# A change to a kernel

A Trainium2 kernel in Tile. Each change is traced through the code before it is run; then its result is given, and at the end why.

## The inputs

From the reference program:

~~~python
D_MODEL = 1024
BATCH = 1
SEQ = 512
DEPTH = 2
N_META = 16
S5_GROUP = 16
S5_GROUPS = D_MODEL // S5_GROUP
S5_STATE = 64
N_HEADS = 16
HEAD_DIM = D_MODEL // N_HEADS
D_FF = ((8 * D_MODEL + 3 * 256 - 1) // (3 * 256)) * 256
Q_BLOCK = 128
N_A_LAYERS = DEPTH // 2
N_B_LAYERS = DEPTH - N_A_LAYERS
RMS_EPS = 1e-6
DT_MIN = 1e-3
DT_MAX = 1e-1
kernel_name = "s5_yoco_stickbreaking_hybrid"
_drawn_inputs = setup_inputs
def setup_inputs(seed: int = 0) -> dict:
    key = jax.random.key(seed)
    ks = jax.random.split(key, 24)
    f32 = jnp.float32
    G, P, C = S5_GROUPS, S5_STATE, S5_GROUP
    HD = N_HEADS * HEAD_DIM
    x = jax.random.normal(ks[0], (BATCH, SEQ, D_MODEL), f32)
    meta_tokens = jax.random.normal(ks[1], (N_META, D_MODEL), f32)
    norm_mix = 1.0 + 0.02 * jax.random.normal(ks[2], (DEPTH, D_MODEL), f32)
    norm_ffn = 1.0 + 0.02 * jax.random.normal(ks[3], (DEPTH, D_MODEL), f32)
    n_idx = jnp.arange(P, dtype=f32)
    s5_a_re = -0.5 + 0.01 * jax.random.normal(ks[4], (N_A_LAYERS, G, P), f32)
    s5_a_im = math.pi * n_idx + 0.01 * jax.random.normal(ks[5], (N_A_LAYERS, G, P), f32)
    s5_log_dt = jax.random.uniform(ks[6], (N_A_LAYERS, G), f32, math.log(DT_MIN), math.log(DT_MAX))
    s5_b_re = jax.random.normal(ks[7], (N_A_LAYERS, G, P, C), f32) * (2 * C) ** -0.5
    s5_b_im = jax.random.normal(ks[8], (N_A_LAYERS, G, P, C), f32) * (2 * C) ** -0.5
    s5_c_re = jax.random.normal(ks[9], (N_A_LAYERS, G, C, P), f32) * P ** -0.5
    s5_c_im = jax.random.normal(ks[10], (N_A_LAYERS, G, C, P), f32) * P ** -0.5
    s5_d = jax.random.normal(ks[11], (N_A_LAYERS, D_MODEL), f32)
    s5_w_glu = jax.random.normal(ks[12], (N_A_LAYERS, D_MODEL, 2 * D_MODEL), f32) * D_MODEL ** -0.5
    norm_kv = 1.0 + 0.02 * jax.random.normal(ks[13], (D_MODEL,), f32)
    w_kv = jax.random.normal(ks[14], (D_MODEL, 2 * HD), f32) * D_MODEL ** -0.5
    w_q = jax.random.normal(ks[15], (N_B_LAYERS, D_MODEL, HD), f32) * D_MODEL ** -0.5
    w_o = jax.random.normal(ks[16], (N_B_LAYERS, HD, D_MODEL), f32) * HD ** -0.5
    w_ffn_in = jax.random.normal(ks[17], (DEPTH, D_MODEL, 2 * D_FF), f32) * D_MODEL ** -0.5
    w_ffn_out = jax.random.normal(ks[18], (DEPTH, D_FF, D_MODEL), f32) * D_FF ** -0.5
    norm_final = 1.0 + 0.02 * jax.random.normal(ks[19], (D_MODEL,), f32)
    return {"x": x, "meta_tokens": meta_tokens, "norm_mix": norm_mix, "norm_ffn": norm_ffn,
            "s5_a_re": s5_a_re, "s5_a_im": s5_a_im, "s5_log_dt": s5_log_dt,
            "s5_b_re": s5_b_re, "s5_b_im": s5_b_im, "s5_c_re": s5_c_re, "s5_c_im": s5_c_im,
            "s5_d": s5_d, "s5_w_glu": s5_w_glu, "norm_kv": norm_kv, "w_kv": w_kv,
            "w_q": w_q, "w_o": w_o, "w_ffn_in": w_ffn_in, "w_ffn_out": w_ffn_out,
            "norm_final": norm_final}
def setup_inputs(seed=0):
    import zlib
    import numpy as np
    out = dict(_drawn_inputs(seed))
    spreads = {}
    factors = {'norm_mix': 5.137,
     'norm_ffn': 2.989,
     's5_a_re': 8.0,
     'norm_kv': 4.878,
     'norm_final': 2.846}
    for name, (base, spread) in spreads.items():
        noise = np.random.default_rng([zlib.crc32(name.encode()), seed]).standard_normal(out[name].shape)
        drawn = base * np.exp(spread * noise) if base else spread * noise
        out[name] = __import__('jax').numpy.asarray(drawn.astype(out[name].dtype))
    for name, factor in factors.items():
        out[name] = (out[name] * factor).astype(out[name].dtype)
    return out
~~~

## The kernel

This version passes the check below. Parts that the changes do not touch are left out, as marked.

~~~python
import math
from contextlib import ExitStack
import numpy as np
import concourse.bass as bass
import concourse.tile as tile
from concourse import mybir
from concourse._compat import with_exitstack
F32 = mybir.dt.float32
F32R = mybir.dt.float32r
BF16 = mybir.dt.bfloat16
I32 = mybir.dt.int32
ACTF = mybir.ActivationFunctionType
ALU = mybir.AluOpType
PSUM = bass.MemoryType.PSUM
DRAM = bass.MemoryType.DRAM
D = 1024
KD = D // 128
NTOK = 528
NREAL = 512
T = 8
NCH = NTOK // T
NG = 64
NPAIR = NG // 2
NST = 64
# ... lines 25 to 30 stand in the diff
FILLS = {3: (3, 3), 4: (5, 4), 5: (4, 4), 6: (5, 5), 7: (2, 3), 8: (2, 4), 9: (2, 5)}
N1F = len(GLU1)
PAIRS = (6, 0, 4, 1, 3, 2, 5, 7)
HD = 64
DFF = 2816
KF = DFF // 128
EPS = 1e-6
# ... lines 38 to 43 stand in the diff
    nc = tc.nc
    pe, dve, act, pool, sp = nc.tensor, nc.vector, nc.scalar, nc.gpsimd, nc.sync
    base = ctx.enter_context(tc.tile_pool(name="base", bufs=1))
    raw_p = ctx.enter_context(tc.tile_pool(name="wraw", bufs=3))
    wh_p = ctx.enter_context(tc.tile_pool(name="wh", bufs=3))
    wl_p = ctx.enter_context(tc.tile_pool(name="wl", bufs=3))
    rs_p = ctx.enter_context(tc.tile_pool(name="rs", bufs=1))
    x_p = ctx.enter_context(tc.tile_pool(name="xs", bufs=1))
    dram = ctx.enter_context(tc.tile_pool(name="dram", bufs=1, space=DRAM))
    h = [base.tile([128, NTOK], F32, tag=f"h{k}", name=f"h{k}") for k in range(KD)]
    gv = base.tile([128, 7, KD], F32, tag="gv", name="gv")
    ident = base.tile([128, 128], F32, tag="ident", name="ident")
# ... lines 56 to 111 stand in the diff
            kk = k0 + k
            if k == split_at and k > 0:
                w_split(state["use"] - 1 + AHEAD)
            terms = list(enumerate(((wh, xh), (wh, xl), (wl, xh))))
            order = [(j, c) for j in terms for c in cols]
            if by_bank and k == 0:
                order.sort(key=lambda t: t[1])
            for (j, (w, x)), (pc, c0, n) in order:
                pe.matmul(ps[pc][:, 0:n], lhsT=w[:, k, :], rhs=x[kk][:, c0:c0 + n],
                          start=(first and k == 0 and j == 0), stop=(last and k == nk - 1 and j == 2))
            yield
    def mm_tile(ps, xh, xl, cols, first=True, last=True):
        for _ in mm_steps([ps[:, 0], ps[:, 1]], xh, xl, cols, first, last):
            pass
    COLS_A = [(0, 0, 264), (1, 264, 264)]
    def x_tiles(n, lo=0, hi=KD, pre="x"):
        a = [x_p.tile([128, n], F32R, tag=f"{pre}h{k}", name=f"xh{k}") for k in range(lo, hi)]
        b = [x_p.tile([128, n], F32R, tag=f"{pre}l{k}", name=f"xl{k}") for k in range(lo, hi)]
        return a, b
    def split_x(k, xh, xl, n, gain):
        if gain is None:
            act.activation(out=xh[k], in_=h[k][:, 0:n], func=ACTF.Copy)
            dve.tensor_tensor(out=xl[k], in0=h[k][:, 0:n], in1=xh[k], op=ALU.subtract)
        else:
# ... lines 136 to 141 stand in the diff
            e.tensor_tensor(out=ssq, in0=h[k][:, 0:n], in1=h[k][:, 0:n], op=ALU.mult)
        else:
            sq = rs_p.tile([128, NTOK], F32, tag="sq", name="sq")
            e.tensor_tensor(out=sq[:, 0:n], in0=h[k][:, 0:n], in1=h[k][:, 0:n], op=ALU.mult)
            e.tensor_tensor(out=ssq, in0=ssq, in1=sq[:, 0:n], op=ALU.add)
    def new_ssq(n):
        t = rs_p.tile([128, NTOK], F32, tag="ssq", name="ssq")
        return t[:, 0:n]
    def make_rstd(ps, ssq, n, tmp, mid=None):
        m = n // 2
# ... lines 152 to 158 stand in the diff
        act.preload_act_table_set("natural_log_exp_and_others")
        act.activation(out=t, in_=v, func=ACTF.Ln)
        act.activation(out=rn, in_=t, func=ACTF.Exp, scale=-0.5)
        if mid:
            mid()
        dve.tensor_tensor(out=t, in0=rn, in1=rn, op=ALU.mult)
        dve.tensor_tensor(out=t, in0=t, in1=v, op=ALU.mult)
        dve.tensor_scalar(out=t, in0=t, scalar1=-0.5, scalar2=1.5, op0=ALU.mult, op1=ALU.add)
        dve.tensor_tensor(out=rn, in0=rn, in1=t, op=ALU.mult)
        return r
    sp.dma_start(out=gv, in_=gvec)
    dve.memset(ones, 1.0)
    dve.memset(epsc, EPS)
    act.preload_act_table_set("trig_and_small")
    with ExitStack() as s5x:
        s5 = s5x.enter_context(tc.tile_pool(name="s5", bufs=1))
        psum = s5x.enter_context(tc.tile_pool(name="psA", bufs=3, space=PSUM))
        pstg = s5x.enter_context(tc.tile_pool(name="psS", bufs=1, space=PSUM))
        def bank2(name):
            return psum.tile([128, 2, 512], F32, tag="b2", name=name)
        def bank1(name):
            return pstg.tile([128, 512], F32, tag=name, name=name)
        ct = s5.tile([128, NPAIR, NCH], F32, tag="ct", name="ct")
        st = s5.tile([128, NPAIR, NCH], F32, tag="st", name="st")
# ... lines 183 to 189 left out
        phx = s5.tile([128, NCH, 24], I32, tag="parts", name="phx")
# ... lines 191 to 194 left out
        io1 = s5x.enter_context(tc.tile_pool(name="io1", bufs=1))
# ... lines 196 to 200 left out
        opd, uu, ett_, oo, stg, vps, ysbs, es, es_b = {}, {}, {}, {}, {}, {}, {}, {}, {}
# ... lines 202 to 211 left out
        def e_stage(o):
# ... lines 213 to 222 left out
            ta = io1.tile([128, 4, n, CH], F32, tag="ta", name="ta")
            tb = io1.tile([128, 4, n, CH], F32, tag="tb", name="tb")
# ... lines 225 to 267 left out
        with tc.tile_pool(name="init", bufs=1) as ini:
# ... lines 269 to 284 left out
                sq = ini.tile([128, 8, NCH], F32, tag=f"sq{j}", name="sq")
# ... lines 286 to 470 left out
        oc = s5x.enter_context(tc.tile_pool(name="oct", bufs=1))
        oc2 = s5x.enter_context(tc.tile_pool(name="oct2", bufs=2))
        oc3 = s5x.enter_context(tc.tile_pool(name="oct3", bufs=3))
# ... lines 474 to 489 left out
            ot = oc3.tile([128, 8, n, CH], F32, tag="ot", name="ot")
            to = oc.tile([128, 8, n, CH], F32, tag="to", name="to")
# ... lines 492 to 570 left out
        def glu1():
            prev = None
            def evac():
                j = len(part)
                if j in (0, 2):
                    t = rs_p.tile([128, 2, 264], F32, tag=("sq", "rstd")[j // 2], name="part")
                elif j < 6:
                    t = x_p.tile([128, 2, 264], F32, tag={1: "sh0", 3: "sl0", 4: "sh1", 5: "sl1"}[j], name="part")
                elif j < 9:
                    if j == 6:
                        big.append(s5.tile([128, 3, 2, 264], F32, tag="parts", name="parts"))
# ... lines 582 to 606 left out
        for i in range(0, KD + 3):
# ... lines 608 to 637 left out
            elif 0 <= b - 1 < KD:
# ... lines 639 to 645 left out
            if inb:
                z_out(b)
            if ina:
                v_mm(a)
            fill(fl[1])
            if i == 2:
# ... lines 652 to 658 stand in the diff
            if j_ == KD - 1:
                pv = [bank1("sb"), bank1("sc")]
                mm_tile(pg, zh, zl, COLS_A)
                act.activation(out=sg, in_=pg[:, :, 0:264], func=ACTF.Sigmoid)
                for _ in mm_steps(pv, zh, zl, COLS_A):
# ... lines 664 to 673 stand in the diff
                mm_tile(pg, zh, zl, COLS_A)
                if 2 * f + 1 < N1F:
                    dve.tensor_tensor(out=part[2 * f + 1], in0=part[2 * f + 1], in1=pg[:, :, 0:264], op=ALU.add)
                    act.activation(out=sg, in_=part[2 * f + 1], func=ACTF.Sigmoid)
                    dve.tensor_tensor(out=part[2 * f], in0=part[2 * f], in1=pv[:, :, 0:264], op=ALU.add)
                    dve.tensor_tensor(out=sg, in0=sg, in1=part[2 * f], op=ALU.mult)
                elif 2 * f < N1F:
                    act.activation(out=sg, in_=pg[:, :, 0:264], func=ACTF.Sigmoid)
                    dve.tensor_tensor(out=part[2 * f], in0=part[2 * f], in1=pv[:, :, 0:264], op=ALU.add)
                    dve.tensor_tensor(out=sg, in0=sg, in1=part[2 * f], op=ALU.mult)
                else:
# ... lines 685 to 754 stand in the diff
        qk = ax.enter_context(tc.tile_pool(name="qk", bufs=2))
        pj = ax.enter_context(tc.tile_pool(name="pj", bufs=3, space=PSUM))
        pz = ax.enter_context(tc.tile_pool(name="pz", bufs=2, space=PSUM))
        pw = ax.enter_context(tc.tile_pool(name="pw", bufs=2, space=PSUM))
        pp = ax.enter_context(tc.tile_pool(name="pp", bufs=1, space=PSUM))
        def bank(pool_, tag):
            return pool_.tile([128, 512], F32, tag=tag, name=tag)
        keep = ac.tile([128, 128], F32, tag="keep", name="keep")
        hide = rs_p.tile([128, NTOK], F32, tag="sq", name="hide")
        sp.dma_start(out=keep, in_=c_mask[0])
        pool.memset(hide[:, 128:512], 0.0)
        sp.dma_start(out=hide[:, 0:128], in_=c_mask[1])
        qlz = [[ac.tile([128, NREAL], F32R, tag=f"qlz{e}{j}", name="qlz") for e in range(2)] for j in range(2)]
        vm = [ac.tile([128, 2, 128], F32R, tag=f"vm{j}", name="vm") for j in range(2)]
# ... lines 769 to 774 left out
        for j in range(1, 4):
            th, tl = (ac.tile([128, 2, NREAL], F32R, tag=f"{t}{j}", name=f"{t}{j}") for t in ("xqh", "xql"))
            xqh += [th[:, k] for k in range(2)]
            xql += [tl[:, k] for k in range(2)]
        of = [ac.tile([128, NREAL], F32, tag=f"of{k}", name=f"of{k}") for k in range(KD)]
        khl, qhh, ql, vhl = {}, {}, {}, {}
        later, now = [], [0]
        rb = []
        def scaled(ps, src_ps):
            dve.tensor_tensor(out=ps[:, 0:264], in0=src_ps[0][:, 0:264], in1=rb[0][:, 0:264], op=ALU.mult)
            dve.tensor_tensor(out=ps[:, 264:528], in0=src_ps[1][:, 0:264], in1=rb[0][:, 264:528], op=ALU.mult)
        def hold(it):
            next(it)
            for _ in it:
                yield
        def split_q(lo, hi):
            for k in range(lo, hi):
                split_x(k, xqh, xql, NREAL, G_MIX1)
        def proj_k(hp):
            ps = [bank(pj, "pj"), bank(pj, "pj")]
            it = hold(mm_steps(ps, kvh, kvl, COLS_A, split_at=5, by_bank=hp > 0))
            if not rb:
                for _ in range(5):
                    next(it)
# ... lines 799 to 805 stand in the diff
            scaled(kf, ps)
            def piece(hh_):
                t = qk.tile([128, NTOK], F32R, tag=f"k{hh_}", name=f"k{hh_}")
                a, b = 64 * hh_, 64 - 64 * hh_
                act.activation(out=t[a:a + 64], in_=kf[a:a + 64], func=ACTF.Copy)
                dve.tensor_tensor(out=t[b:b + 64], in0=kf[a:a + 64], in1=t[a:a + 64], op=ALU.subtract)
                khl[2 * hp + hh_] = t
            for hh_ in range(2):
                later.append((now[0] + (1 + 2 * hh_ if hp else 5), lambda hh_=hh_: piece(hh_)))
            yield
        def proj_q(hp):
            ps = bank(pj, "pj")
            yield from hold(mm_steps([ps], xqh, xql, [(0, 0, NREAL)], split_at=1))
            qf = ac.tile([128, NTOK], F32, tag="kf", name="qf")[:, 0:NREAL]
            dve.scalar_tensor_tensor(out=qf, in0=ps, scalar=0.125, in1=rb[0][:, 0:NREAL], op0=ALU.mult, op1=ALU.mult)
            def piece(hh_):
                th = qk.tile([128, NREAL], F32R, tag=f"qh{hh_}", name=f"qh{hh_}")
# ... lines 823 to 825 left out
                tl = qlz[hp % 2][hh_]
# ... lines 827 to 841 left out
            vf = ac.tile([128, NTOK], F32, tag="kf" if hp else "ob", name="vf")
# ... lines 843 to 865 left out
        def att_z(hd, i):
# ... lines 867 to 874 left out
            ga = ac.tile([128, n], F32, tag=f"ga{i}", name=f"ga{i}")
# ... lines 876 to 883 left out
            elif i == 1:
                scan(0, 400, 1.0)
                last = units.pop((hd, "last"))
# ... lines 887 to 898 left out
        def att_t(hd, gi):
# ... lines 900 to 926 left out
            tl = ac.tile([128, off], F32R, tag=f"wl{gi}", name="wtl")
# ... lines 928 to 930 left out
        def att_pv(hd):
            hp, hh_ = divmod(hd, 2)
            ps = bank(pp, "pv")
            t, m = vhl[hp]
            seq = [(kt, i) for kt in (3, 2, 1, 0, 4) for i in range(1 if kt == 4 else 2)]
# ... lines 936 to 939 left out
            ob = ac.tile([128, NTOK], F32, tag="ob", name="ob")[0:64, 0:NREAL]
            act.activation(out=ob, in_=ps[64:128], func=ACTF.Copy)
            dve.tensor_tensor(out=of[hp][64 * hh_:64 * hh_ + 64], in0=ps[0:64], in1=ob, op=ALU.add)
        def micro(w):
            ev = {}
            def put(hd, zs, ts, pv):
                for i, s_ in enumerate(zs):
                    ev.setdefault(s_, []).append(lambda i=i: att_z(hd, i))
                for g, s_ in enumerate(ts):
                    ev.setdefault(s_, []).append(lambda g=g: att_t(hd, g))
                if pv is not None:
                    ev.setdefault(pv, []).append(lambda: att_pv(hd))
# ... lines 952 to 969 left out
        def o_mm(wd, ps, k):
            wh, wl = wd[0]
            for j, (w, x) in enumerate(((wh, oh), (wh, ol), (wl, oh))):
                pe.matmul(ps, lhsT=w[:, k, :], rhs=x[k], start=(k == 0 and j == 0), stop=(k == KD - 1 and j == 2))
        def o_pre():
            def spare(j):
                return lambda: [ac.tile([128, 8, 128], F32R, tag=f"{t}{j}", name=t) for t in ("xqh", "xql")]
# ... lines 977 to 1000 left out
        for w in range(2 * KD + 2):
            ev = micro(w)
            for s_ in range(12):
                now[0] = 12 * w + s_
                next(steps_it, None)
                while later and later[0][0] <= now[0]:
                    later.pop(0)[1]()
                for e in ev.get(s_, []):
                    e()
        osplit(KD - 1)
        for _ in steps_it:
            pass
        opre.append((w_next(0), bank(pz, "z")))
# ... lines 1014 to 1020 stand in the diff
                o_mm(wd, ps, KD - 1)
                if d < 2:
                    w_split(state["split"])
            else:
# ... lines 1025 to 1070 stand in the diff
                dve.tensor_tensor(out=tt, in0=rr, in1=rr, op=ALU.mult)
                dve.scalar_tensor_tensor(out=tt, in0=tt, scalar=-0.5, in1=vv, op0=ALU.mult, op1=ALU.mult)
# ... lines 1073 to 1079 stand in the diff
        def scale(c, k, r):
            dve.scalar_tensor_tensor(out=fo[k][:, cs(c)], in0=h[k][:, cs(c)], scalar=gv[:, G_FIN, k:k + 1], in1=r, op0=ALU.mult, op1=ALU.mult)
            q = sp if k % 2 else act
            q.dma_start(out=out[k][:, cs(c)], in_=fo[k][:, cs(c)])
        box = {}
        def h1():
            box["rp"] = sums(0)
            box["rr"] = chain(0, box["rp"])
        def h2():
# ... lines 1089 to 1095 stand in the diff
            scale(0, k, box["rb"])
        rr1 = chain(1, rp1)
        for k in range(3, KD):
            scale(0, k, box["rb"])
# ... lines 1100 to 1106 stand in the diff
def _pack(i):
    f = np.float32
    a = {k: np.asarray(v) for k, v in i.items()}
    tok = np.concatenate([a["meta_tokens"], a["x"][0]], 0)
    c = np.ascontiguousarray
    o = {}
    o["xu"] = c(tok.reshape(NCH, T, NG, CH)[:, ::-1].transpose(1, 3, 2, 0).reshape(128, NG, NCH))
    o["xn"] = c(tok[::-1].T.reshape(KD, 128, NTOK).transpose(1, 0, 2))
# ... lines 1115 to 1123 left out
    gu = gp(g0)
    def dup(x, y):
        return np.concatenate([x.transpose(1, 0, 2), y.transpose(1, 0, 2)], 0)
    c1, c2, b2 = dup(cr, cr), dup(ci, ci), dup(br, bi)
# ... lines 1128 to 1141 left out
    def pw(w, order=None):
        kt, n = w.shape[0] // 128, w.shape[1] // 128
# ... lines 1144 to 1158 left out
def kernel(**inputs):
# ... lines 1160 to 1166 left out
    for name in _ORDER:
        arrays[f"in_{name}"] = packed[name]
        args.append(nc.dram_tensor(f"in_{name}", packed[name].shape, _mybir.dt.float32, kind="ExternalInput").ap())
    args.append(nc.dram_tensor("out_0", (KD, 128, NREAL), _mybir.dt.float32, kind="ExternalOutput").ap())
# ... lines 1171 to 1175 left out
~~~

## The check

Each version is built for the chip and then run in the instruction-level simulator with its race detector on. The run must end, and the outputs must be finite and agree with the reference within bounds. A version can fail by a data race, a semaphore race, a deadlock, NaN or inf, wrong values, a read of memory that it has not written, or a refusal by the build. The simulator fills memory that was never written with NaN and refuses most reads of bytes that still belong to an earlier tile. Tile gives a tile its slot at its first write; tiles of one tag take their slots in the order in which the code first writes them, while other ready work may be reordered; a deadlock over slots is found when the kernel is built. The race detector takes semaphore waits and drains, with what follows from them, as order. Queue order serves between TensorE's matmuls and transposes, except in the row-tile case below; on another engine it does not order a compute instruction's write after an earlier compute instruction's read, whatever the distance. It also counts as data races, when nothing orders them, two engines on one PSUM bank and 32-partition quadrant, reads included; two matmuls from different row tiles of one tiling mode into one bank and quadrant; and two Pool instructions in which different Q7 cores both read or both write the same 16 partitions, the cores being counted from each operand's start partition. A wait on an engine's compute instruction covers its earlier compute instructions. Most reads of SBUF or PSUM bytes last written under another tensor's name are refused, padding included.

## Change 1, to the kernel above

~~~diff
--- before.py
+++ after.py
@@ -25,6 +25,21 @@
 CH = 16
 NH = 16
 AHEAD = 2
+BAHEAD = 4
+CHUNKS = ((0, 6), (6, 14), (14, 22))
+WHICH = {1: "A11", 2: "A12", 3: "S4", 4: "A22", 5: "S1", 6: "S2", 7: "S3"}
+XOF = {1: "B11", 2: "B21", 3: "B22", 4: "T4", 5: "T1", 6: "T2", 7: "T3"}
+def products(f0, f1):
+    out = []
+    for f in range(f0, f1):
+        if f == 0:
+            out += [(1, 0), (1, 1), (5, 0), (5, 1)]
+        elif f > 1:
+            out += [(1, f), (5, f)]
+        if f > f0:
+            out += [(3, f - 1), (4, f - 1)]
+        out += [(6, f), (2, f), (7, f)]
+    return out + [(3, f1 - 1), (4, f1 - 1)]
 SQB = 6
 PADW = (T - 1) * CH
 GLU1 = (2, 2, 2, 3, 3, 3, 4, 4, 5, 5, 5, 6, 7)
@@ -38,6 +53,11 @@
 MAGIC = 12582912.0
 G_MIX0, G_FFN0, G_KV, G_MIX1, G_FFN1, G_FIN, G_D = range(7)
 OFF = {0: 0, 1: 128, 2: 256, 3: 384}
+class Off:
+    def __init__(self, d, k0):
+        self.d, self.k0 = d, k0
+    def __getitem__(self, k):
+        return self.d[k - self.k0]
 @with_exitstack
 def trunk_kernel(ctx, tc, xu, xn, prm, octp, gvec, c_id, c_rev, c_i16, c_blk, c_mask,
                  w_glu, w_in0, w_out0, w_kv, w_q, w_o, w_in1, w_out1, out):
@@ -56,56 +76,151 @@
     ones = base.tile([128, 128], F32, tag="ones", name="ones")
     epsc = base.tile([128, 1], F32, tag="epsc", name="epsc")
     steps = []
+    lq, step_of = [], {}
+    def add_d(src, f, k0, nk):
+        lq.append((len(steps), src, f, k0, nk, "w", len(steps)))
+        steps.append(("d", src, f, k0, nk))
     def add_w(src, n, kt):
         for f in range(n):
-            k0 = 0
-            while k0 < kt:
-                nk = min(8, kt - k0)
-                steps.append((src, f, k0, nk))
-                k0 += nk
+            for k0 in range(0, kt, 8):
+                add_d(src, f, k0, min(8, kt - k0))
+    def add_ffn(L, w_in, w_out):
+        seen = set()
+        for f0, f1 in CHUNKS:
+            for m, f in products(f0, f1):
+                if f not in seen:
+                    seen.add(f)
+                    for e in range(2):
+                        home = "w" if f % 2 == 0 or (f == 1 and e == 0) else "gu"[e]
+                        lq.append((("g", "u")[e] + str((L, f)), w_in, 2 * f + e, 0, KD, home, len(steps)))
+                step_of[L, m, f] = len(steps)
+                steps.append(("b", L, m, f))
+            for d in range(KD):
+                add_d(w_out, d, f0, f1 - f0)
     for f in range(N1F):
-        steps.append((w_glu, f, 0, GLU1[f]))
+        add_d(w_glu, f, 0, GLU1[f])
     for f in (2 * p_ + j for p_ in PAIRS for j in ((0, 1) if p_ != PAIRS[-1] else (1, 0))):
         k0 = GLU1[f] if f < N1F else 0
-        steps.append((w_glu, f, k0, KD - k0))
-    add_w(w_in0, 2 * KF, KD)
-    add_w(w_out0, KD, KF)
+        add_d(w_glu, f, k0, KD - k0)
+    add_ffn(0, w_in0, w_out0)
     for hp in range(KD):
         kqv = [(w_kv, hp, 0, KD), (w_q, hp, 0, KD), (w_kv, KD + hp, 0, KD)]
-        steps.extend(kqv if hp else [kqv[0], kqv[2], kqv[1]])
+        for a in (kqv if hp else [kqv[0], kqv[2], kqv[1]]):
+            add_d(*a)
     add_w(w_o, KD, KD)
-    add_w(w_in1, 2 * KF, KD)
-    add_w(w_out1, KD, KF)
+    add_ffn(1, w_in1, w_out1)
     raws, splits, alt = {}, {}, []
     state = {"load": 0, "split": 0, "use": 0}
+    scope, sums, half = {}, {}, []
+    def last_split(key):
+        if isinstance(key, int):
+            return key
+        L, f = eval(key[1:])
+        return step_of[L, 2 if key[0] == "g" else 4, f]
+    homes = {}
+    free_at = []
+    for key, *_, home, first in lq:
+        past = homes.setdefault(home if home == "w" else (home, key.split(",")[0][1:]), [])
+        bufs = {"w": 3, "g": 1, "u": 2}[home]
+        free_at.append(last_split(past[-bufs]) if len(past) >= bufs else -1)
+        past.append(key)
+    def loads_to(i, horizon):
+        while state["load"] < len(lq):
+            key, src, f, k0, nk, home, first = lq[state["load"]]
+            if free_at[state["load"]] >= state["split"] or first > i + horizon:
+                return
+            if home == "w":
+                r = raw_p.tile([128, 8, 128], F32, tag="raw", name=f"raw{state['load']}")
+            else:
+                L = int(key[2])
+                if L not in scope:
+                    return
+                r = scope[L].tile([128, 8, 128], F32, tag=f"raw{home}", name=f"raw{home}", bufs={"g": 1, "u": 2}[home])
+            sp.dma_start(out=r[:, 0:nk, :], in_=src[f, :, k0 * 128:(k0 + nk) * 128].rearrange("p (k m) -> p k m", m=128))
+            raws[key] = r
+            state["load"] += 1
     def w_load(n):
-        while state["load"] <= min(n, len(steps) - 1):
-            i = state["load"]
-            src, f, k0, nk = steps[i]
-            r = raw_p.tile([128, 8, 128], F32, tag="raw", name=f"raw{i}")
-            sp.dma_start(out=r[:, 0:nk, :], in_=src[f, :, k0 * 128:(k0 + nk) * 128].rearrange("p (k m) -> p k m", m=128))
-            raws[i] = r
-            state["load"] += 1
+        loads_to(n, 0)
+    def sum_tile(L, f, tag):
+        if (L, f, tag) == (0, 0, "S1") or (L, f, tag) == (1, 0, "S1"):
+            t = rs_p.tile([128, NTOK], F32, tag="rstd", name="S1")
+            return t[:, 0:512].rearrange("p (k m) -> p k m", m=128)
+        return scope[L].tile([128, 4, 128], F32, tag=tag, name=tag, bufs=2)
+    def make_sum(L, f, tag):
+        g, u = raws[f"g{(L, f)}"], raws[f"u{(L, f)}"]
+        a11, a12, a21, a22 = g[:, 0:4], g[:, 4:8], u[:, 0:4], u[:, 4:8]
+        t = sum_tile(L, f, tag)
+        a, b, op = {"S1": (a21, a22, ALU.add), "S2": (sums.get((L, f, "S1")), a11, ALU.subtract),
+                    "S3": (a11, a21, ALU.subtract), "S4": (a12, sums.get((L, f, "S2")), ALU.subtract)}[tag]
+        pool.tensor_tensor(out=t, in0=a, in1=b, op=op)
+        sums[L, f, tag] = t
+    def all_sums(L, f):
+        for tag in ("S1", "S2", "S3", "S4"):
+            if (L, f, tag) not in sums:
+                make_sum(L, f, tag)
+    def block(L, m, f):
+        g, u = raws.get(f"g{(L, f)}"), raws.get(f"u{(L, f)}")
+        which = WHICH[m]
+        if which in ("A11", "A12"):
+            return None if g is None else g[:, 0:4] if which == "A11" else g[:, 4:8]
+        if which == "A22":
+            return None if u is None else u[:, 4:8]
+        return sums.get((L, f, which))
+    def sums_ahead(i, to):
+        for j in range(max(0, i - 4), min(i + to, len(steps) - 1) + 1):
+            if steps[j][0] == "b" and steps[j][2] == 5 and f"u{(steps[j][1], steps[j][3])}" in raws and steps[j][1] in scope:
+                all_sums(steps[j][1], steps[j][3])
     def w_split(n):
         while state["split"] <= min(n, len(steps) - 1):
             i = state["split"]
-            w_load(i + 2)
-            src, f, k0, nk = steps[i]
-            r = raws.pop(i)[:, 0:nk, :]
-            if alt:
-                wh, wl = alt.pop(0)()
+            if steps[i][0] == "d":
+                loads_to(i, 2)
+                src, f, k0, nk = steps[i][1:]
+                r = raws.pop(i)[:, 0:nk, :]
+                if alt:
+                    wh, wl = alt.pop(0)()
+                else:
+                    wh = wh_p.tile([128, 8, 128], F32R, tag="wh", name=f"wh{i}")
+                    wl = wl_p.tile([128, 8, 128], F32R, tag="wl", name=f"wl{i}")
+                act.activation(out=wh[:, 0:nk, :], in_=r, func=ACTF.Copy)
+                dve.tensor_tensor(out=wl[:, 0:nk, :], in0=r, in1=wh[:, 0:nk, :], op=ALU.subtract)
+                splits[i] = (wh, wl)
             else:
-                wh = wh_p.tile([128, 8, 128], F32R, tag="wh", name=f"wh{i}")
-                wl = wl_p.tile([128, 8, 128], F32R, tag="wl", name=f"wl{i}")
-            act.activation(out=wh[:, 0:nk, :], in_=r, func=ACTF.Copy)
-            dve.tensor_tensor(out=wl[:, 0:nk, :], in0=r, in1=wh[:, 0:nk, :], op=ALU.subtract)
-            splits[i] = (wh, wl)
+                _, L, m, f = steps[i]
+                loads_to(i, 11)
+                sums_ahead(i, 5)
+                r = block(L, m, f)
+                if r is None:
+                    return
+                if half:
+                    wh, wl = half.pop()
+                else:
+                    wh_ = wh_p.tile([128, 8, 128], F32R, tag="wh", name=f"wh{i}")
+                    wl_ = wl_p.tile([128, 8, 128], F32R, tag="wl", name=f"wl{i}")
+                    half.append((wh_[:, 4:8], wl_[:, 4:8]))
+                    wh, wl = wh_[:, 0:4], wl_[:, 0:4]
+                act.activation(out=wh, in_=r, func=ACTF.Copy)
+                dve.tensor_tensor(out=wl, in0=r, in1=wh, op=ALU.subtract)
+                splits[i] = (wh, wl)
             state["split"] += 1
+            loads_to(state["split"], 11 if steps[i][0] == "b" else 2)
     def w_next(ahead=AHEAD):
         i = state["use"]
         w_split(i + ahead)
         state["use"] += 1
-        return splits.pop(i), steps[i][3], steps[i][2]
+        return splits.pop(i), steps[i][4], steps[i][3]
+    tile_no, opened = [], False
+    for st in steps:
+        tile_no.append(tile_no[-1] + (not opened) if tile_no else 0)
+        opened = st[0] == "b" and not opened
+    def b_next(ahead=BAHEAD):
+        i = state["use"]
+        n = min(i + ahead, len(steps) - 1)
+        while tile_no[n] > tile_no[i] + 2:
+            n -= 1
+        w_split(n)
+        state["use"] += 1
+        return splits.pop(i)
     def mm_steps(ps, xh, xl, cols, first=True, last=True, split_at=0, by_bank=False):
         (wh, wl), nk, k0 = w_next(AHEAD if split_at == 0 else AHEAD - 1)
         for k in range(nk):
@@ -136,6 +251,62 @@
             g = gv[:, gain, k:k + 1]
             act.activation(out=xh[k], in_=h[k][:, 0:n], func=ACTF.Copy, scale=g)
             dve.scalar_tensor_tensor(out=xl[k], in0=h[k][:, 0:n], scalar=g, in1=xh[k], op0=ALU.mult, op1=ALU.subtract)
+    def split_g(hi, lo, src, g):
+        act.activation(out=hi, in_=src, func=ACTF.Copy, scale=g)
+        dve.scalar_tensor_tensor(out=lo, in0=src, scalar=g, in1=hi, op0=ALU.mult, op1=ALU.subtract)
+    def split_p(hi, lo, src):
+        act.activation(out=hi, in_=src, func=ACTF.Copy)
+        dve.tensor_tensor(out=lo, in0=src, in1=hi, op=ALU.subtract)
+    class Combos:
+        def __init__(self, n, gain):
+            self.n, self.m, self.gain, self.t, self.c = n, n // 2, gain, {}, {}
+            for i in range(2):
+                self.put("B11", i, f"sh{i}", f"sl{i}")
+        def put(self, name, i, th, tl):
+            a = x_p.tile([128, 2, self.m], F32R, tag=th, name=name + "h")
+            b = x_p.tile([128, 2, self.m], F32R, tag=tl, name=name + "l")
+            for e in range(2):
+                self.c[name, 2 * i + e] = (a[:, e], b[:, e])
+        def main(self):
+            for q, name in enumerate(("T1", "T2", "B21", "T3")):
+                for i in range(2):
+                    self.put(name, i, f"xh{2 * q + i}", f"xl{2 * q + i}")
+        def g(self, k):
+            return gv[:, self.gain, k:k + 1]
+        def h(self, k, e):
+            return h[k][:, e * self.m:(e + 1) * self.m]
+        def stt(self, out, k, e, b):
+            dve.scalar_tensor_tensor(out=out, in0=self.h(k, e), scalar=self.g(k), in1=b, op0=ALU.mult, op1=ALU.subtract)
+        def first(self, j, b1, t1):
+            act.activation(out=b1, in_=h[j][:, 0:self.n], func=ACTF.Copy, scale=self.g(j))
+            self.stt(t1, j, 1, b1[:, 0:self.m])
+            self.t["b", j], self.t["T1", j] = b1, t1
+        def second(self, j, t2, t3):
+            self.stt(t2, j + 4, 1, self.t["T1", j])
+            self.stt(t3, j + 4, 1, self.t["b", j][:, self.m:self.n])
+            self.t["T2", j], self.t["T3", j] = t2, t3
+        def split(self, name, j):
+            if name == "B11":
+                split_g(*self.c[name, j], self.h(j, 0), self.g(j))
+            elif name == "B21":
+                split_g(*self.c[name, j], self.h(j + 4, 0), self.g(j + 4))
+            elif name == "B22":
+                split_g(*self.c[name, j], self.h(j + 4, 1), self.g(j + 4))
+            else:
+                split_p(*self.c[name, j], self.t[name, j])
+        def extras(self, p):
+            for name in ("B22", "T4"):
+                for i in range(2):
+                    a, b = (p.tile([128, 2, self.m], F32R, tag=f"{name}{e}{i}", name=name) for e in range(2))
+                    for e in range(2):
+                        self.c[name, 2 * i + e] = (a[:, e], b[:, e])
+        def fourth(self, j, t):
+            t = t[:, 0:self.m]
+            th, tl = self.c["T2", j]
+            self.stt(t, j + 4, 0, th)
+            dve.tensor_tensor(out=t, in0=t, in1=tl, op=ALU.subtract)
+            self.t["T4", j] = t
+            self.split("T4", j)
     def ssq_add(k, ssq, n, first):
         e = pool
         if first:
@@ -152,7 +323,8 @@
         r = rs_p.tile([128, NTOK], F32, tag="rstd", name="rstd")
         v, t = tmp
         for j in range(2):
-            pe.matmul(ps[j][:, 0:m], lhsT=ones, rhs=ssq[:, j * m:(j + 1) * m], start=True, stop=True)
+            for i, t_ in enumerate(ssq):
+                pe.matmul(ps[j][:, 0:m], lhsT=ones, rhs=t_[:, j * m:(j + 1) * m], start=(i == 0), stop=(i == len(ssq) - 1))
         for j in range(2):
             dve.tensor_scalar(out=v[:, j * m:(j + 1) * m], in0=ps[j][:, 0:m], scalar1=1.0 / D, scalar2=EPS, op0=ALU.mult, op1=ALU.add)
         rn, v, t = r[:, 0:n], v[:, 0:n], t[:, 0:n]
@@ -652,7 +824,6 @@
                 w_split(AHEAD)
         fill(1000)
         ssq = new_ssq(NTOK)
-        xh, xl = x_tiles(NTOK, 0, 2, "s")
         for j_, f in enumerate(PAIRS):
             sg = oc.tile([128, 2, 264], F32, tag=("t1", "t2", "w")[f % 3], name="sg")
             pg = bank2("pg")
@@ -664,10 +835,6 @@
                     pass
                 for j in range(2):
                     dve.tensor_tensor(out=sg[:, j], in0=sg[:, j], in1=pv[j][:, 0:264], op=ALU.mult)
-                xr = x_tiles(NTOK, 2)
-                xh, xl = xh + xr[0], xl + xr[1]
-                for k in range(2, KD - 1):
-                    split_x(k, xh, xl, NTOK, G_FFN0)
             else:
                 pv = bank2("pv")
                 mm_tile(pv, zh, zl, COLS_A)
@@ -685,70 +852,139 @@
                     act.activation(out=sg, in_=pg[:, :, 0:264], func=ACTF.Sigmoid)
                     dve.tensor_tensor(out=sg, in0=sg, in1=pv[:, :, 0:264], op=ALU.mult)
             pool.tensor_tensor(out=h[f], in0=h[f], in1=sg.rearrange("p a b -> p (a b)"), op=ALU.add)
-            ssq_add(f, ssq, NTOK, j_ == 0)
+            if j_ < KD - 1:
+                ssq_add(f, ssq, NTOK, j_ == 0)
             if j_ == KD - 2:
-                for k in range(2):
-                    split_x(k, xh, xl, NTOK, G_FFN0)
-    def ffn(xh, xl, n, cols, ssq, gain_out, ssq_out, xo, extra=None, tail=None):
+                cx = Combos(NTOK, G_FFN0)
+                tm = [s5.tile([128, 5, 264], F32, tag=t, name="tmp") for t in ("ct", "st")]
+                to = [oc3.tile([128, 3, 264], F32, tag="ot", name="tmp") for _ in range(2)]
+                tb = [oc.tile([128, NTOK], F32, tag=f"m{i}", name="tmpb") for i in range(2)]
+                for j in range(4):
+                    cx.split("B11", j)
+                for j in range(4):
+                    b1, t3 = (tm[j].rearrange("p a b -> p (a b)")[:, 0:NTOK], tm[j][:, 2:5]) if j < 2 else (tb[j - 2], to[j - 2])
+                    cx.first(j, b1, t3[:, 0])
+                    cx.t["s", j] = t3
+                for j in range(3):
+                    cx.second(j, cx.t["s", j][:, 1], cx.t["s", j][:, 2])
+                make_sum(0, 0, "S1")
+        sq7 = rs_p.tile([128, NTOK], F32, tag="sq", name="sq7")
+        act.activation(out=sq7, in_=h[KD - 1], func=ACTF.Square)
+        w_split(step_of[0, 5, 0])
+        cx.main()
+        for j in range(4):
+            cx.split("T1", j)
+        cx.second(3, cx.t["s", 3][:, 1], cx.t["s", 3][:, 2])
+        for name in ("T2", "T3"):
+            for j in range(4):
+                cx.split(name, j)
+    def ffn(L, cx, n, cols, ssq, before, gain_out, ssq_out, xo, extra=None, tail=None):
         m = n // 2
         with ExitStack() as fx:
+            fs = fx.enter_context(tc.tile_pool(name="fs", bufs=1))
             hp_ = fx.enter_context(tc.tile_pool(name="hid", bufs=1))
             ft = fx.enter_context(tc.tile_pool(name="ft", bufs=2))
-            psum = [fx.enter_context(tc.tile_pool(name=f"psF{j}", bufs=2, space=PSUM)) for j in range(2)]
-            def bank2(name, j):
-                return psum[j].tile([128, 2, 512], F32, tag="b2", name=name)
-            hh = [hp_.tile([128, n], F32R, tag=f"hh{k}", name=f"hh{k}") for k in range(KF)]
-            hl = [hp_.tile([128, n], F32R, tag=f"hl{k}", name=f"hl{k}") for k in range(KF)]
-            rstd = None
-            for f in range(KF):
-                if len(cols) == 2:
-                    pg, pu = bank2("pg", 0), bank2("pu", 1)
-                    mm_tile(pg, xh, xl, cols)
-                    mm_tile(pu, xh, xl, cols)
-                    ga, ua = pg[:, :, 0:m], pu[:, :, 0:m]
-                    shp = lambda t: t.rearrange("p (a b) -> p a b", a=2)
-                else:
-                    pgu = bank2("pgu", f % 2)
-                    mm_tile(pgu, xh, xl, [(0, 0, n)])
-                    mm_tile(pgu, xh, xl, [(1, 0, n)])
-                    ga, ua = pgu[:, 0, 0:n], pgu[:, 1, 0:n]
-                    shp = lambda t: t
-                if rstd is None:
-                    rp = bank2("rp", 1)
-                    rstd = make_rstd([rp[:, 0], rp[:, 1]], ssq, n, [ft.tile([128, n], F32, tag=x, name=x) for x in ("g", "s")])
-                rv = shp(rstd[:, 0:n])
-                g_ = ft.tile([128, n], F32, tag="g", name="g")
-                s_ = ft.tile([128, n], F32, tag="s", name="s")
-                dve.tensor_tensor(out=shp(g_), in0=ga, in1=rv, op=ALU.mult)
-                act.activation(out=s_, in_=g_, func=ACTF.Silu)
-                pool.tensor_tensor(out=s_, in0=s_, in1=rstd[:, 0:n], op=ALU.mult)
-                dve.tensor_tensor(out=shp(s_), in0=shp(s_), in1=ua, op=ALU.mult)
-                act.activation(out=hh[f], in_=s_, func=ACTF.Copy)
-                dve.tensor_tensor(out=hl[f], in0=s_, in1=hh[f], op=ALU.subtract)
-            for d in range(KD):
-                if tail and d == KD - 1:
-                    tail(bank2, hh, hl)
-                    break
-                ps = bank2("po", d % 2)
-                c = cols
-                mm_tile(ps, hh, hl, c, True, False)
-                mm_tile(ps, hh, hl, c, False, False)
-                mm_tile(ps, hh, hl, c, False, True)
-                if len(cols) == 2:
-                    hv = h[d][:, 0:n].rearrange("p (a b) -> p a b", a=2)
-                    dve.tensor_tensor(out=hv, in0=hv, in1=ps[:, :, 0:m], op=ALU.add)
-                else:
-                    dve.tensor_tensor(out=h[d][:, 0:n], in0=h[d][:, 0:n], in1=ps[:, 0, 0:n], op=ALU.add)
-                if xo is not None:
-                    split_x(d, xo[0], xo[1], n, gain_out)
-                if extra:
-                    extra(d)
-                ssq_add(d, ssq_out, n, d == 0)
-    split_x(KD - 1, xh, xl, NTOK, G_FFN0)
-    ssq2 = new_ssq(NTOK)
-    kvh, kvl = x_tiles(NTOK)
-    xqh, xql = x_tiles(NREAL, 0, 2, "s")
-    ffn(xh, xl, NTOK, COLS_A, ssq, G_KV, ssq2, (kvh, kvl), lambda d: split_x(d, xqh, xql, NREAL, G_MIX1) if d < 2 else None)
+            psum = fx.enter_context(tc.tile_pool(name="psF", bufs=2, space=PSUM))
+            scope[L] = fs
+            def bank(tag):
+                return psum.tile([128, 512], F32, tag=tag, name=tag)
+            cx.extras(fs)
+            def late(q):
+                if q in (1, 2):
+                    for j in (2 * q - 2, 2 * q - 1):
+                        cx.split("B22", j)
+                elif q in (3, 4):
+                    for j in (2 * q - 6, 2 * q - 5):
+                        cx.fourth(j, hp_.tile([128, n], F32, tag=f"hh{j}", name="t4"))
+            st_, rstd = {}, None
+            hh, hl = {}, {}
+            def mm(p, ps, first, last):
+                wh, wl = b_next()
+                for k in range(4):
+                    xh, xl = cx.c[XOF[p], k]
+                    for j, (w, x) in enumerate(((wh, xh), (wh, xl), (wl, xh))):
+                        pe.matmul(ps[:, 0:m], lhsT=w[:, k], rhs=x, start=(first and k == 0 and j == 0),
+                                  stop=(k == 3 and j == 2), skip_group_check=True)
+            def half_tile(tag):
+                return ft.tile([128, m], F32, tag=tag, name=tag)
+            def add(out, a, b):
+                dve.tensor_tensor(out=out, in0=a, in1=b, op=ALU.add)
+            for c, (f0, f1) in enumerate(CHUNKS):
+                for q, (p, f) in enumerate(products(f0, f1)):
+                    s = st_.setdefault(f, {})
+                    tag = {1: "X", 2: "X", 5: "Z", 3: "Z", 6: "Y", 7: "W", 4: "W"}[p]
+                    if p in (1, 5, 6, 7):
+                        s[tag] = bank(tag)
+                    mm(p, s[tag], p in (1, 5, 6, 7), True)
+                    ps = s[tag][:, 0:m]
+                    if c == 0 and q == 0:
+                        before()
+                    if c == 0:
+                        late(q)
+                    if p == 1:
+                        s["m1"] = half_tile("m1")
+                        act.activation(out=s["m1"], in_=ps, func=ACTF.Copy)
+                    elif p == 6:
+                        s["u1"], s["uu"] = half_tile("u1"), ft.tile([128, n], F32, tag="uu", name="uu")
+                        add(s["u1"], ps, s["m1"])
+                        add(s["uu"][:, m:n], s["Z"][:, 0:m], s["u1"])
+                        if rstd is None:
+                            rp = [bank("Y"), bank("W")]
+                            rstd = make_rstd(rp, ssq, n, [ft.tile([128, n], F32, tag=x, name=x) for x in ("g", "s")])
+                    elif p == 2:
+                        s["g"] = ft.tile([128, n], F32, tag="g", name="g")
+                        dve.tensor_tensor(out=s["g"][:, 0:m], in0=ps, in1=rstd[:, 0:m], op=ALU.mult)
+                    elif p == 7:
+                        add(s["uu"][:, m:n], ps, s["uu"][:, m:n])
+                    elif p == 3:
+                        g_ = s["g"]
+                        add(g_[:, m:n], ps, s["u1"])
+                        dve.tensor_tensor(out=g_[:, m:n], in0=g_[:, m:n], in1=rstd[:, m:n], op=ALU.mult)
+                        s["s"] = ft.tile([128, n], F32, tag="s", name="s")
+                        act.activation(out=s["s"], in_=g_, func=ACTF.Silu)
+                        pool.tensor_tensor(out=s["s"], in0=s["s"], in1=rstd[:, 0:n], op=ALU.mult)
+                    elif p == 4:
+                        add(s["uu"][:, 0:m], ps, s["u1"])
+                        i = f - f0
+                        hh[i] = hp_.tile([128, n], F32R, tag=f"hh{i}", name=f"hh{i}")
+                        hl[i] = hp_.tile([128, n], F32R, tag=f"hl{i}", name=f"hl{i}")
+                        dve.tensor_tensor(out=s["s"], in0=s["s"], in1=s["uu"], op=ALU.mult)
+                        act.activation(out=hh[i], in_=s["s"], func=ACTF.Copy)
+                        dve.tensor_tensor(out=hl[i], in0=s["s"], in1=hh[i], op=ALU.subtract)
+                        st_.pop(f)
+                last = c == len(CHUNKS) - 1
+                for d in range(KD):
+                    if last and tail and d == KD - 1:
+                        tail(bank, hh, hl, f1 - f0)
+                        break
+                    ps = [bank(t) for t in ("XY", "ZW")[d % 2][0:len(cols)]]
+                    for _ in mm_steps(ps, Off(hh, f0), Off(hl, f0), cols):
+                        pass
+                    for pc, c0, nn in cols:
+                        dve.tensor_tensor(out=h[d][:, c0:c0 + nn], in0=h[d][:, c0:c0 + nn], in1=ps[pc][:, 0:nn], op=ALU.add)
+                    if not last:
+                        continue
+                    if xo is not None:
+                        split_x(d, xo()[0], xo()[1], n, gain_out)
+                    if extra:
+                        extra(d)
+                    ssq_add(d, ssq_out(), n, d == 0)
+    lazy = {}
+    def once(name, make):
+        def get():
+            if name not in lazy:
+                lazy[name] = make()
+            return lazy[name]
+        return get
+    def b21(cx):
+        def go():
+            for j in range(4):
+                cx.split("B21", j)
+        return go
+    xkv, xq = once("kv", lambda: x_tiles(NTOK)), once("q", lambda: x_tiles(NREAL, 0, 2, "s"))
+    get2 = once("ssq2", lambda: new_ssq(NTOK))
+    ffn(0, cx, NTOK, COLS_A, [ssq, sq7], b21(cx), G_KV, get2, xkv, lambda d: split_x(d, xq()[0], xq()[1], NREAL, G_MIX1) if d < 2 else None)
+    (kvh, kvl), (xqh, xql), ssq2 = xkv(), xq(), get2()
     ssq3 = new_ssq(NREAL)
     with ExitStack() as ax:
         ac = ax.enter_context(tc.tile_pool(name="ac", bufs=1))
@@ -799,7 +1035,7 @@
                     yield
                 split_q(2, 6)
                 rp = [bank(pw, "w"), bank(pw, "w")]
-                rb.append(make_rstd(rp, ssq2, NTOK, [ac.tile([128, NTOK], F32, tag=x, name=x) for x in ("kf", "ob")], lambda: split_q(6, KD)))
+                rb.append(make_rstd(rp, [ssq2], NTOK, [ac.tile([128, NTOK], F32, tag=x, name=x) for x in ("kf", "ob")], lambda: split_q(6, KD)))
                 act.preload_act_table_set("sigmoid_and_others")
             yield from it
             kf = ac.tile([128, NTOK], F32, tag="kf", name="kf")
@@ -1014,7 +1250,10 @@
         for k in range(KD - 1):
             o_mm(*opre[4], k)
         o_mm(*opre[3], 6)
-        x2h, x2l = x_tiles(NREAL, 0, 2, "s")
+        cx = Combos(NREAL, G_FFN1)
+        tb = [ac.tile([128, NREAL], F32, tag=t, name="tmpb") for t in ("ga0", "kf", "ob", "wh0")]
+        ta = [ac.tile([128, 2, 256], F32, tag=t, name="tmpa") for t in ("wl0", "qlz00", "qlz01", "qlz10")]
+        tt = [ac.tile([128, 256], F32, tag=t, name="tmpt") for t in ("ga1", "ga2", "wh2", "wl2")]
         for d in range(KD):
             if d < 5:
                 wd, ps = opre[d]
@@ -1025,46 +1264,57 @@
                 wd, ps = w_next(), bank(pj, "pj") if d < KD - 1 else bank(pw, "w")
                 for k in range(KD):
                     o_mm(wd, ps, k)
-            if d == KD - 1:
-                xr = x_tiles(NREAL, 2)
-                x2h, x2l = x2h + xr[0], x2l + xr[1]
-                for k in range(2, KD - 1):
-                    split_x(k, x2h, x2l, NREAL, G_FFN1)
             dve.tensor_tensor(out=h[d][:, 0:NREAL], in0=h[d][:, 0:NREAL], in1=ps, op=ALU.add)
-            ssq_add(d, ssq3, NREAL, d == 0)
-            if d < 2 or d == KD - 1:
-                split_x(d, x2h, x2l, NREAL, G_FFN1)
-    ssq4 = new_ssq(NREAL)
+            if d < KD - 1:
+                ssq_add(d, ssq3, NREAL, d == 0)
+            else:
+                sq7 = rs_p.tile([128, NTOK], F32, tag="sq", name="sq7")[:, 0:NREAL]
+                act.activation(out=sq7, in_=h[d][:, 0:NREAL], func=ACTF.Square)
+                make_sum(1, 0, "S1")
+                w_split(step_of[1, 5, 0])
+                cx.main()
+                for j in range(4):
+                    cx.split("T1", j)
+            if d < 4:
+                cx.split("B11", d)
+                cx.first(d, tb[d], ta[d][:, 0])
+            else:
+                cx.second(d - 4, ta[d - 4][:, 1], tt[d - 4])
+        for name in ("T2", "T3"):
+            for j in range(4):
+                cx.split(name, j)
+    get4 = once("ssq4", lambda: new_ssq(NREAL))
     HN = NREAL // 2
-    def tail(bank2, hh, hl):
+    def tail(bank, hh, hl, nk):
         d = KD - 1
         fo = [x_p.tile([128, NREAL], F32, tag=f"xh{k}", name=f"fo{k}") for k in range(KD)]
-        parts = [w_next() for _ in range(3)]
-        seq = [(wd, k, k0 + k) for wd, nk, k0 in parts for k in range(nk)]
-        banks = [bank2("po", j) for j in range(2)]
+        wd = w_next()[0]
+        seq = [(wd, k, k) for k in range(nk)]
+        banks = [bank("X"), bank("Z")]
+        ssq4 = get4()
         sq7 = x_p.tile([128, NREAL], F32, tag="xl0", name="sq7")
         sml = x_p.tile([128, 16], F32, tag="xl2", name="sml")
         def cs(c):
             return slice(c * HN, c * HN + HN)
         def half(c, hooks):
-            ps = banks[c][:, 0, 0:HN]
+            ps = banks[c][:, 0:HN]
             for i, ((wh, wl), k, kk) in enumerate(seq):
                 for fn in hooks.get(i, ()):
                     fn()
                 for j, (w, x) in enumerate(((wh, hh), (wh, hl), (wl, hh))):
-                    pe.matmul(ps, lhsT=w[:, k, :], rhs=x[kk][:, cs(c)], start=(i == 0 and j == 0), stop=(i == KF - 1 and j == 2))
+                    pe.matmul(ps, lhsT=w[:, k, :], rhs=x[kk][:, cs(c)], start=(i == 0 and j == 0), stop=(i == nk - 1 and j == 2))
         def add_sq(c):
-            dve.tensor_tensor(out=h[d][:, cs(c)], in0=h[d][:, cs(c)], in1=banks[c][:, 0, 0:HN], op=ALU.add)
+            dve.tensor_tensor(out=h[d][:, cs(c)], in0=h[d][:, cs(c)], in1=banks[c][:, 0:HN], op=ALU.add)
             act.activation(out=sq7[:, cs(c)], in_=h[d][:, cs(c)], func=ACTF.Square)
         def sums(c):
-            rp = bank2("rp", c)
+            rp = bank("YW"[c])
             for j in range(2):
                 for q, t in enumerate((ssq4, sq7)):
-                    pe.matmul(rp[:, 0, j:j + 1], lhsT=t[:, c * HN + 128 * j:c * HN + 128 * j + 128], rhs=ones[:, 0:1], start=(q == 0), stop=(q == 1))
+                    pe.matmul(rp[:, j:j + 1], lhsT=t[:, c * HN + 128 * j:c * HN + 128 * j + 128], rhs=ones[:, 0:1], start=(q == 0), stop=(q == 1))
             return rp
         def chain(c, rp):
             vv, tt, rr = (sml[:, 6 * c + 2 * j:6 * c + 2 * j + 2] for j in range(3))
-            dve.tensor_scalar(out=vv, in0=rp[:, 0, 0:2], scalar1=1.0 / D, scalar2=EPS, op0=ALU.mult, op1=ALU.add)
+            dve.tensor_scalar(out=vv, in0=rp[:, 0:2], scalar1=1.0 / D, scalar2=EPS, op0=ALU.mult, op1=ALU.add)
             dve.tensor_scalar(out=tt.bitcast(I32), in0=vv.bitcast(I32), scalar1=1, scalar2=None, op0=ALU.logical_shift_right)
             dve.tensor_scalar(out=rr.bitcast(I32), in0=tt.bitcast(I32), scalar1=-1.0, scalar2=float(0x5F3759DF), op0=ALU.mult, op1=ALU.add)
             for _ in range(3):
@@ -1073,7 +1323,7 @@
                 dve.scalar_tensor_tensor(out=rr, in0=tt, scalar=1.5, in1=rr, op0=ALU.add, op1=ALU.mult)
             return rr
         def spread(c, rr, rp):
-            rb = rp[:, 1, 0:HN]
+            rb = bank("XZ"[c])[:, 0:HN]
             for j in range(2):
                 pe.matmul(rb[:, 128 * j:128 * j + 128], lhsT=rr[:, j:j + 1].to_broadcast([128, 128]), rhs=ident, start=True, stop=True)
             return rb
@@ -1089,7 +1339,7 @@
             box["rb"] = spread(0, box["rr"], box["rp"])
         half(0, {})
         add_sq(0)
-        half(1, {8: (h1,), 20: (h2,)})
+        half(1, {3: (h1,), 7: (h2,)})
         add_sq(1)
         rp1 = sums(1)
         for k in range(3):
@@ -1100,7 +1350,7 @@
         rb1 = spread(1, rr1, rp1)
         for k in range(KD):
             scale(1, k, rb1)
-    ffn(x2h, x2l, NREAL, [(0, 0, NREAL)], ssq3, None, ssq4, None, tail=tail)
+    ffn(1, cx, NREAL, [(0, 0, NREAL)], [ssq3, sq7], b21(cx), None, get4, None, tail=tail)
 def _build(tc, *args):
     with tc.manual_schedule():
         trunk_kernel(tc, *args)
~~~

### Trace

1. The hunks in order:
 - Constants, `products`, and class `Off`, which rebases an index.
 - The weight queue: `steps` now has "d" and "b" entries. `lq`, `free_at` and `loads_to` gate the tags `raw` (3), `rawg` (1), `rawu` (2). Pool-built sums `S1`..`S4`. `w_split` fills half `wh`/`wl` tiles, and `b_next` uses them.
 - `Combos`: operand combinations, most of them in x_p tags `sh*`, `sl*`, `xh*`, `xl*`, B22 and T4 in the pool given to `extras`.
 - `make_rstd` takes a list of squares.
 - The GLU end: temporaries in tags `ct`, `st`, `ot`, `m0`, `m1`; `sq7` in `sq`.
 - `ffn` rewritten: pool `fs`; PSUM tags X, Y, Z, W, two banks each.
 - Attention end: temporaries in ac tags.
 - `tail`: nk = 8, hooks at 3 and 7, banks from X, Y, Z, W.

2. Does the algebra give the same g and u? With A11, A12 the K halves of g, A21, A22 those of u, and B the K half by token half: S1=A21+A22, S2=S1-A11, S3=A11-A21, S4=A12-S2. `first` gives T1=B12-B11. `second` gives T2=B22-T1 and T3=B22-B12. `fourth` gives B21-T2h-T2l, the negative of the usual T4. X = M1+M2 is g's first half. `u1` = M6+M1. Z+M3+u1 is g's second half. `uu[:, m:n]` = M5+u1+M7 is u's second half. W = M7+M4 with the flipped sign, plus u1, is u's first half. All four agree.

3. Do the resumed accumulations hold? `start=(first and k == 0 and j == 0)` is true only for products 1, 5, 6, 7. Products 2, 3, 4 write the same bank and columns with no start. By the Trainium skill's PSUM page, bits stay set until another `first_mm` in that bank, and a synchronised read of a partial sum is allowed. Each accumulator has its own bank, so no other start clears it. `skip_group_check=True` covers the repeated stop.

4. PSUM slots: 4 tags x 2 = 8 banks. X holds (1,0),(1,1); (1,2) reuses X0, whose last read is at (2,0). Z2 at (5,2) follows (3,0). `rp` takes Y slot 1 and W slot 0 at (6,0). Then (7,0) takes W slot 1, (6,1) Y slot 0, (7,1) W slot 0, each after its reader. The output phase alternates X/Y and Z/W, in layer 1 only X and Z. No cycle.

5. Can a load be missing when its step is split? Number chunk 0: 0 (1,0), 1 (1,1), 2 (5,0), 3 (5,1), 4 (6,0), 5 (2,0), 6 (7,0), 7 (3,0), 8 (4,0), 9 (6,1), 10 (2,1), 12 (1,2), 13 (5,2), 42-49 outputs. `raw` order is g0, u0, g1, g2, u2, g4, u4, d0, ... g2 is free after 5 and needed at 12; u2 after 8, needed at 13; g4 after 10, needed at 26; u4 after 17, needed at 27. g5 (`rawg`) is free after 24, needed at 33. d0 after 22, d1 after 31, d2 after 36, d3 after 42 and needed at 45. Chunk 1: g6 after 47, u6 after 48, needed at 50 and 51; g8 after 49, u8 after 53, needed at 62 and 63. Every load has a free slot in time.

6. Before the first `ffn`, `make_sum(0, 0, "S1")` needs g0 and u0. With K the first "b" step, the second product of the pair before the last has i=K-3 and calls `w_split(K-1)`. Splitting K-2 loads g0 (free after K-3). The trailing `loads_to(state["split"], ...)` loads u0, then g1. Present. u1 waits for `scope`, and is first needed at split 3, inside `ffn`. In layer 1, d=6 splits K and loads g0, u0 and g1; d=7 splits K+1, and then S1 is made.

7. Sum slots, two each. f=2 is made at i=9: S4(0) was read at 7. f=3 at 15: S4(1) was read at 14. f=4 at 22: read at 21. f=8 at 58: S4(6) was read at 57. Tight by one step but in order. S1(0,0) sits in tag `rstd`; its reads (split 2 and the making of S2) come inside the first `b_next`, before `make_rstd` writes that tag at (6,0).

8. Split tiles: products number 7 per f, so chunks have 42, 56, 56 blocks, all even, and `half` is empty at each boundary. `tile_no[n] > tile_no[i] + 2` keeps at most three tiles live, equal to `bufs=3`. At i=41, n stops at 43. In 49, `w_next` reaches 51, a single tile.

9. Are combination sources intact when read? B21 is split in `before()`, B22 at q=1,2, T4 at q=3,4; needed at q=5, 7, 8. h is first updated after product 41. The four `t4` tiles in `hh0`..`hh3` are read before `hh[0]` is written at (4,0). The block with `sq7` has eight spaces, so it is inside the `s5x` context and the temporaries are still live. h7 is final there and h0..h6 at j_=6, since `PAIRS` ends with 7. `main()` reuses x tags after the last z matmul.

10. Squares: `ssq` lacks index 7 and `sq7` holds it, summed by two matmuls with start on i=0. `ssq2` and `ssq4` are taken lazily, after the old readers. The S1 half-filled `rstd` slot is fully rewritten over 0:n under the new name before reading.

11. Ft slots: m1(2) at 12 follows the read of m1(0) at 4; uu(2) at 16 follows 8; g(2) at 17 follows the Silu at 7. Operands: Pool touches only SBUF; matmul outputs are 264 or 256 columns, within one bank.

12. Space in `ffn`: fs 16896+12288+16384, hid 33792, ft 16896, together 96256 bytes against 92928+8448=101376 before. The tags `m0`, `m1`, and the ac tags `wh0`, `wl0`, `wh2`, `ga1` have left-out sizes and other users; their growth cannot be formed.

13. `tail`: `seq` has 8 entries on `hh[0..7]`, stop at nk-1=7, hooks 3 and 7 both reached, and `spread` writes its own bank X or Z. `w_next` returns `steps[i][4]`, `steps[i][3]`, that is nk and k0, and `Off` turns k0+k back to k.

14. Forecast: no printed line yields a fault. The riskiest new access is the reuse of S4 and raw slots one step behind their last reader, closed by `free_at[...] >= state["split"]` and the i+5 horizon. What remains are left-out tag sizes and holders. A pass is expected.

Verdict before the run: it passes the check (chance of passing: 77 in 100).

### Result

The version passed the check. It also gave the right result on a Trainium2 chip.

## Why change 1 passed

A near version deadlocked:

~~~text
DeadlockException: Deadlock detected!
Tile raw47_3432 (needed by I-3433, InstDMACopy from kernel.py::139) is waiting for a slot of tag 'raw' of pool 'wraw' (bufs=3); all of that tag's slots are held by raw44_3369, raw45_3390, raw46_3409.
Tile wh74_3428 (needed by I-3430, InstActivation from kernel.py::185) is waiting for a slot of tag 'wh' of pool 'wh' (bufs=3); all of that tag's slots are held by wh71_3365, wh72_3386, wh73_3405.
If the tiles on a line above must be live at the same time, raise bufs= for their tag or give some of them another tag.
  line 1414, in kernel: with _tile.TileContext(nc) as tc:
~~~

From that version to this one:

~~~diff
--- before.py
+++ after.py
@@ -210,7 +210,14 @@
         state["use"] += 1
         return splits.pop(i), steps[i][4], steps[i][3]
+    tile_no, opened = [], False
+    for st in steps:
+        tile_no.append(tile_no[-1] + (not opened) if tile_no else 0)
+        opened = st[0] == "b" and not opened
     def b_next(ahead=BAHEAD):
         i = state["use"]
-        w_split(i + ahead)
+        n = min(i + ahead, len(steps) - 1)
+        while tile_no[n] > tile_no[i] + 2:
+            n -= 1
+        w_split(n)
         state["use"] += 1
         return splits.pop(i)
~~~

The easiest place to break is the end of a chunk, where half-tile "b" steps meet whole-tile "d" steps. There are 29 GLU steps, so chunk 0's 42 products are steps 29 to 70 and its outputs are 71 to 78. Inside the products, four steps ahead spans three `wh` tiles. At step 70 the near version's `w_split(i + ahead)` reached 74: the tile of steps 69 and 70, plus 71, 72, 73 and 74, with `bufs=3`.

The message shows `wh74` waiting on `wh71`, `wh72` and `wh73`. `wh71` is freed only by the first output matmuls, which need every `hh`. The copy into the last one, `act.activation(out=hh[i], in_=s["s"], func=ACTF.Copy)`, is written after step 70's product, so it stands behind the blocked `wh74` activation on the same engine. That cycle follows from the code; the message lists only the slots. `raw47` is a consequence: `raw44` holds the data of step 74, and `raw45` and `raw46` the next two.

`while tile_no[n] > tile_no[i] + 2` lowers step 70's reach to 72, three tiles. The deciding rule comes from the message: a tile needed before its holders can be released waits for ever. The near version produced no program; this version also gave the right result on the chip.

The trace in hindsight. The forecast was right. Step 8 decided it: it counted the tiles at the boundary and quoted the `tile_no` limit against `bufs=3`, with "At i=41, n stops at 43" correct (steps 70 and 72 in absolute numbers). It did not follow the `hh` copy that closes the cycle.

Step 7 is partly false: "(split 2 and the making of S2) come inside the first `b_next`". Split 2 is made earlier, by `w_split(step_of[0, 5, 0])` before `ffn`; only S2 is made inside.

Step 11 is false in "matmul outputs are 264 or 256 columns": in layer 1 the output phase calls `mm_steps` with `[(0, 0, NREAL)]`, which is 512 columns. In float32 that is exactly one bank, so the conclusion stands.

Step 6 places some loads too late. The trailing `loads_to` after the split of K-3 already loads g0, before K-2 is split. In layer 1 the same calls have loaded g0, u0 and g1 once K-1 is split, at d=1, not at d=6. The data is present earlier than the step says, so its conclusion stands.

Step 14 calls the S4 and raw slots the riskiest access; the near run shows the tile limit was.

The pass settles the space that step 12 could not form because of left-out tags.

To carry over. When a prefetch distance is counted in steps and the steps take different shares of a tile, count live tiles at each change of kind. Check too whether the extra split stands on its engine's queue ahead of work that the holders' readers need.
